# A change to a kernel

A Trainium2 kernel in Tile. Each change is traced through the code before it is run; then its result is given, and at the end why.

## The inputs

From the reference program:

~~~python
D_MODEL = 1024
BATCH = 1
SEQ = 512
DEPTH = 1
CHUNK = 64
LEFT_CHUNKS = 8
BAND = (LEFT_CHUNKS + 1) * CHUNK
N_HEADS = 8
HEAD_DIM = 64
ATTN_W = N_HEADS * HEAD_DIM
CONV_W = D_MODEL // 2
CONV_K = 3
MAX_REL_PAST = 256
NUM_REL = (CHUNK - 1) + MAX_REL_PAST + 1
PLE_DIM = 256
N_GROUPS = 4
EXPERTS_PER_GROUP = 8
N_EXPERTS = N_GROUPS * EXPERTS_PER_GROUP
TOP_K = 2
D_EXPERT = 512
BLK = 128
EPS = 1e-6
IN_WIDTHS = [ATTN_W, ATTN_W, ATTN_W, CONV_W, CONV_W, CONV_W, D_MODEL, D_MODEL]
IN_TOTAL = sum(IN_WIDTHS)
SPLITS = [int(v) for v in np.cumsum(IN_WIDTHS)[:-1]]
DEPTH_2 = 2
N_META = 16
N_A_LAYERS = DEPTH_2 // 2
N_B_LAYERS = DEPTH_2 - N_A_LAYERS
POOL_WINDOWS = (2, 4, 8, 16)
N_POOL_GROUPS = len(POOL_WINDOWS)
POOL_GROUP_DIM = D_MODEL // N_POOL_GROUPS
N_Q_HEADS = D_MODEL // HEAD_DIM
N_KV_HEADS = max(1, N_Q_HEADS // 8)
GROUP = N_Q_HEADS // N_KV_HEADS
ATTN_DIM = N_Q_HEADS * HEAD_DIM
KV_DIM = N_KV_HEADS * HEAD_DIM
WINDOW = 128
BLOCK = 128
N_BUCKETS = 32
def setup_inputs(seed=0):
    out = dict(first_inputs(seed))
    for name, value in second_inputs(seed + 1).items():
        if name != "x":
            out[name + "_2"] = value
    return out
def setup_inputs(seed=0):
    import zlib
    import numpy as np
    out = dict(_drawn_inputs(seed))
    spreads = {}
    factors = {'g_q': 6.283,
     'g_k': 4.637,
     'b_group': 41.143,
     'b_router': 3.684,
     'g_ple': 30.944,
     'b_ple_gate': 32.838,
     'b_k_2': 51.991,
     'b_q_2': 5.808,
     'sinks_2': 8.0}
    for name, (base, spread) in spreads.items():
        noise = np.random.default_rng([zlib.crc32(name.encode()), seed]).standard_normal(out[name].shape)
        drawn = base * np.exp(spread * noise) if base else spread * noise
        out[name] = __import__('jax').numpy.asarray(drawn.astype(out[name].dtype))
    for name, factor in factors.items():
        out[name] = (out[name] * factor).astype(out[name].dtype)
    return out
~~~

## The kernel

This version passes the check below. Parts that the changes do not touch are left out, as marked.

~~~python
import math
from collections import deque
from contextlib import ExitStack
import numpy as np
import concourse.bass as bass
import concourse.tile as tile
from concourse import mybir
from concourse.masks import make_identity
F32 = mybir.dt.float32
F32R = mybir.dt.float32r
F16 = mybir.dt.float16
BF16 = mybir.dt.bfloat16
I32 = mybir.dt.int32
AF = mybir.ActivationFunctionType
OP = mybir.AluOpType
AX = mybir.AxisListType
P = 128
D = 1024
S = 512
NT = S // P
KC = D // P
EPS = 1e-6
NEG = -1e30
N_META = 16
L2 = S + N_META
HALF = L2 // 2
D_FF = 2816
FC = D_FF // P
N_E = 32
U = 2048
SL = 64
WIDE = {"wide": 6, "wide2": 2}
TURN = 2
# ... lines 34 to 39 stand in the diff
def bcast(ap, n):
    return bass.AP(tensor=ap.tensor, offset=ap.offset, ap=[[0, n]] + [list(x) for x in ap.ap])
class Rows:
    def __init__(self, net, ats):
        self.net, self.nc, self.ats = net, net.nc, ats
    def choose(self, j):
        n = len(self.ats)
        if j == 0:
            self.one = self.net.picks.tile([P, NT, 2, SL], F32, tag="one", name="one", bufs=2)[:, :, :n]
        self.nc.vector.tensor_tensor(self.one[:, :, j], self.net.slot[:, None, :].to_broadcast([P, NT, SL]),
                                     self.ats[j][:, :, None].to_broadcast([P, NT, SL]), OP.is_equal)
    def gather(self, k0):
        n = len(self.ats)
        if k0 % 4 == 0:
            self.ps = self.net.tmp()[:, :4 * n * SL].rearrange("p (k a) -> p k a", k=4)
        for k in range(k0, k0 + 2):
            for t in range(NT):
                self.nc.tensor.matmul(self.ps[:, k % 4], self.net.n2[t][:, k * P:(k + 1) * P],
                                      self.one[:, t].rearrange("p j s -> p (j s)"), start=t == 0, stop=t == NT - 1)
    def split(self, k0):
        n = len(self.ats)
        if k0 == 0:
            self.x = self.net.pw.tile([P, 2, KC, 2 * SL], F32R, tag="xT", name="xT", bufs=2)[:, :n]
        x = self.x[:, :, k0:k0 + 4].rearrange("p j k a -> p k j a")
        self.net.split(x[:, :, :, :SL], x[:, :, :, SL:], self.ps.rearrange("p k (j s) -> p k j s", j=n))
class Block:
    def __init__(self, net, pool, rows, j, si, y2):
        self.net, self.nc, self.pool = net, net.nc, pool
        self.rows, self.j, self.si, self.y2 = rows, j, si, y2
        self.ps, self.sb, self.py = [None, None], [None, None], None
    def mm(self, i, k0, w, n=4):
        if k0 == 0:
            self.ps[i] = self.net.acc()
        for r in range(n):
            for k, x in enumerate(w(r)):
                kc = k0 + r
                self.nc.tensor.matmul(self.ps[i], self.rows.x[:, self.j, kc], x, start=kc + k == 0, stop=kc == KC - 1 and k == 1)
    def evac(self, i):
        sb = self.sb[i] = self.pool.tile([P, 4, P], F32, tag="gu", name="gu")
        self.nc.scalar.copy(sb.rearrange("q fc p -> q p fc"), self.ps[i].rearrange("q (p fc) -> q p fc", fc=4))
    def fold(self, i):
        if i == 0:
            self.pt = self.net.tmp()
        for fc in range(4):
            c0 = 256 * i + SL * fc
            self.nc.tensor.matmul(self.pt[:, c0:c0 + SL], self.sb[i][:, fc], self.net.sel, start=True, stop=True)
    def silu(self):
        self.hd = self.pool.tile([P, 256], F32, tag="hd", name="hd")
        self.nc.scalar.activation(self.hd, self.pt[:, 0:256], AF.Silu)
    def mult(self):
        self.nc.vector.tensor_tensor(self.hd, self.pt[:, 256:512], self.hd, OP.mult)
# ... lines 91 to 98 stand in the diff
                for k, x in enumerate(w(fc - f0, slice(512 * hf, 512 * hf + 512))):
                    self.nc.tensor.matmul(self.py[hf], self.hT[:, fc], x, start=fc + k == 0, stop=fc == 3 and k == 1)
    def add(self):
        self.ys = self.pool.tile([SL, D], F32, tag="ys", name="ys")
        for hf in range(2):
            y = self.ys[:, 512 * hf:512 * hf + 512]
            self.nc.scalar.copy(y, self.py[hf][SL:, :])
            self.nc.vector.tensor_tensor(y, self.py[hf][:SL, :], y, OP.add)
    def scatter(self):
        return self.nc.gpsimd.indirect_dma_start(
            out=self.y2, out_offset=bass.IndirectOffsetOnAxis(ap=self.si(), axis=0), in_=self.ys, in_offset=None,
            bounds_check=2 * S - 1, oob_is_err=False)
class Net:
    def __init__(self, ctx, tc, a):
        self.ctx, self.tc, self.nc, self.a = ctx, tc, tc.nc, a
        nc = self.nc
        pool = lambda name, bufs, **k: ctx.enter_context(tc.tile_pool(name=name, bufs=bufs, **k))
        self.const = pool("const", 1)
        self.small = pool("small", 4)
        self.ps = pool("ps", 1, space=bass.MemoryType.PSUM)
        self.dram = pool("scratch", 1, space=bass.MemoryType.DRAM)
        self.wp = pool("wp", 1)
        self.keep = pool("keep", 1, reuse_waits="tile")
        self.front = ExitStack()
        self.wide = self.front.enter_context(tc.tile_pool(name="wide", bufs=1, reuse_waits="tile"))
        self.n_ = 0
        self.wr, self.wn, self.raw_wide, self.cut_wide = 0, 0, (0,), (0,)
        c = self.const
        self.ident = c.tile([P, P], F32, name="ident")
        make_identity(nc, self.ident)
        self.mhalf = c.tile([P, 8], F32, name="mhalf")
        nc.gpsimd.memset(self.mhalf, -0.5)
        self.eps = c.tile([P, 8], F32, name="eps")
        nc.gpsimd.memset(self.eps, EPS)
        self.h = self.rows()
    def rows(self):
        x = []
        for _ in range(2):
            self.n_ += 1
            y = self.keep.tile([P, 2 * D], F32, tag="h", bufs=2, name=f"h{self.n_}")
            x += [y[:, :D], y[:, D:]]
        return x
    def acc(self, name="acc"):
        self.n_ += 1
        return self.ps.tile([P, 512], F32, tag="acc", bufs=6, name=f"{name}{self.n_}")
    def tmp(self, name="tmp"):
        self.n_ += 1
        return self.ps.tile([P, 512], F32, tag="tmp", bufs=2, name=f"{name}{self.n_}")
    def load(self, src, shape):
        ra, rb = shape
        assert ra * rb <= U
        self.n_ += 1
        at = self.raw_wide[self.wr % len(self.raw_wide)]
        if at == 1:
            raw = self.slab8()
        elif at == 2:
            raw = self.keep.tile([P, 4 * L2], F32, tag="y", bufs=2, name=f"raw{self.n_}")
        elif at == 3:
            raw = self.keep.tile([P, 2 * D], F32, tag="h", bufs=2, name=f"raw{self.n_}")
        else:
            raw = self.wp.tile([P, U], F32, tag="raw", bufs=2, name=f"raw{self.n_}")
        raw = raw[:, :ra * rb]
        self.wr += 1
        self.nc.sync.dma_start(raw.rearrange("p (a b) -> p a b", a=ra), src)
        step = min(ra, U // 2 // rb)
        return raw, shape, step, [None] * -(-ra // step)
    def slab8(self, tag="wide"):
        self.n_ += 1
        return self.wide.tile([P, U], F32, tag=tag, bufs=WIDE[tag], name=f"{tag}{self.n_}")
    def pair(self, tag="wide"):
        return [self.slab8(tag).bitcast(F32R).rearrange("p (a b) -> p a b", a=4) for _ in range(2)]
    def conv(self, w, i):
        raw, (ra, rb), step, parts = w
        k = min(step, ra - i * step)
        self.n_ += 1
        if self.cut_wide[self.wn % len(self.cut_wide)]:
            x = self.slab8("wide2").bitcast(F32R)
            t = [x[:, :U // 2], x[:, U // 2:]]
        else:
            t = [self.wp.tile([P, U // 2], F32R, tag=tag, bufs=4, name=f"{tag}{self.n_}") for tag in ("whi", "wlo")]
# ... lines 179 to 188 left out
    def parts(self, w):
        return lambda r, cs=slice(None): [x[:, r % w[2], cs] for x in w[3][r // w[2]]]
# ... lines 191 to 202 left out
    def rstd(self, ss, rows, n, eps=True, out=None):
        r = self.small.tile([P, 8], F32, tag="rstd", bufs=8, name="rstd")[:rows, :n] if out is None else out
# ... lines 205 to 213 left out
    def gain(self, pool, src, rows=P, tag="gain", bufs=2):
# ... lines 215 to 218 left out
    def to_feature(self, x, rows, to, col):
        nc = self.nc
        for q in range(2):
            ps = self.tmp()
# ... lines 223 to 227 left out
    def mixer(self):
        nc, tc, a = self.nc, self.tc, self.a
        nT2 = [self.pair() for _ in range(2)]
        nT = lambda kc, cs=slice(None): [x[:, kc % 4, cs] for x in nT2[kc // 4]]
# ... lines 232 to 234 left out
        with tc.tile_pool(name="mx_e", bufs=2, reuse_waits="tile") as pe:
# ... lines 236 to 238 left out
            gm = [self.acc() for _ in range(2)]
            for t in range(NT):
# ... lines 241 to 249 left out
                for hf in range(2):
                    cs = slice(512 * hf, 512 * hf + 512)
# ... lines 252 to 255 left out
        at = ExitStack()
# ... lines 257 to 275 left out
        def tok_group(c0, halves=None, first=None):
            ps = [self.acc() for _ in range(NT)]
            for u in range(2):
# ... lines 279 to 281 left out
                for j0 in range(0, 4, n):
                    for t in range(NT):
                        for j in range(j0, j0 + n):
                            kc = 4 * u + j
                            self.mm3(ps[t], nT(kc, slice(t * P, (t + 1) * P)), w(j), kc == 0, kc == KC - 1)
# ... lines 287 to 290 left out
        def qk(j, dst, ps):
            x4 = pa.tile([P, NT, S], F32, tag="PT", name="x4", bufs=1)
            out = []
            for t in range(NT):
# ... lines 295 to 303 left out
                def turn(t=t, x=x):
                    pst = self.tmp()
# ... lines 306 to 314 left out
        for t, ps in enumerate(tok_group(1024, ks)):
            nc.vector.tensor_tensor(vt[:, t], ps, bb[:, 2], OP.add)
        rel = a["rel1"]
        for h in range(8):
# ... lines 319 to 323 left out
            for t in range(NT):
                n = P * (t + 1)
                pss = self.tmp()
# ... lines 327 to 336 left out
                pst = self.tmp()
# ... lines 338 to 341 left out
            pso = self.tmp()
# ... lines 343 to 346 left out
        def feat_group(c0):
            w = self.weight(w_in[:, :, c0:c0 + 256], (8, 256))
            out = []
            for m in range(2):
                ps = self.acc()
                for kc in range(KC):
                    self.mm3(ps, w(kc, slice(m * P, (m + 1) * P)), nT(kc),
# ... lines 354 to 384 left out
        for g in range(4):
# ... lines 386 to 391 left out
            for nm, c0, bc in (("a", 3072, 24), ("c", 4096, 32)):
                w = self.weight(w_in[:, :, c0 + 256 * g:c0 + 256 * (g + 1)], (8, 256))
                for m in range(2):
                    ps = self.acc()
                    for kc in range(KC):
                        self.mm3(ps, w(kc, slice(m * P, (m + 1) * P)), nT(kc),
# ... lines 398 to 402 left out
            for nm, wsrc, src in (("a", w_pa, ya), ("c", w_pc, yc)):
                w = self.weight(wsrc[:, :, 256 * g:256 * (g + 1)], (4, 256))
                for m in range(2):
                    ps = self.acc()
                    for kc in range(4):
                        self.mm3(ps, w(kc, slice(m * P, (m + 1) * P)), [x[:, kc] for x in src],
# ... lines 409 to 413 left out
    def head(self):
# ... lines 415 to 418 left out
        ps = [self.acc() for _ in range(NT)]
# ... lines 420 to 441 left out
    def out_tile(self, t, k0, k1):
        if k0 == 0:
            self.po = self.acc()
# ... lines 445 to 453 left out
    def logit_rows(self, t):
        nT = self.nT[:, t % 2]
        for q in range(2):
            ps = self.tmp()
# ... lines 458 to 461 left out
    def logits(self, t):
        nT = self.nT[:, t % 2]
        ps = self.acc()
# ... lines 465 to 468 left out
    def logits_out(self, t):
        ps = self.acc()
# ... lines 471 to 486 left out
    def embed(self):
        for u in range(2):
            ps = self.acc().rearrange("p (k b) -> p k b", k=2)
# ... lines 490 to 495 left out
        for hf in range(2):
            for t in range(NT):
                ps = self.acc()
# ... lines 499 to 502 left out
    def warm(self, n):
        ps = self.acc()
# ... lines 505 to 510 left out
        before = pe.tile([P, P], BF16, name="before", bufs=1)
        nc.vector.tensor_scalar(before, iof, 0.0, None, op0=OP.is_gt)
        ones = pe.tile([P, P], BF16, name="ones", bufs=1)
        nc.vector.memset(ones, 1.0)
        slot = self.slot = pr.tile([P, SL], F32, name="slot", bufs=1)
        nc.gpsimd.iota(slot, pattern=[[1, SL]], base=1, channel_multiplier=0, allow_small_or_imprecise_dtypes=True)
# ... lines 517 to 519 left out
        tokv = self.tokv = pr.tile([P, 2, NT], F32, name="tokv", bufs=1)
        nc.gpsimd.iota(tokv, pattern=[[S, 2], [P, NT]], base=1, channel_multiplier=1,
                       allow_small_or_imprecise_dtypes=True)
        self.ones, self.before, self.rank = ones, before, rank
    def route(self):
        nc, pe, pr, lg, rank = self.nc, self.rt, self.pr, self.lg, self.rank
        ones, before, slot, tokv = self.ones, self.before, self.slot, self.tokv
        V, G = nc.vector, nc.gpsimd
        T = lambda shape, name: pe.tile([P] + shape, F32, name=name, bufs=1)
        bc = lambda x, n: x[:, :, None].to_broadcast([P, NT, n])
        gl, el = lg[:, :, 0:4], lg[:, :, 4:36]
        gm, w1_ = T([NT], "gm"), T([NT, 4], "w1_")
        em, g1, first = T([NT, N_E], "em"), T([NT, 4], "g1"), T([3, NT], "first")
        oh = self.oh = [pr.tile([P, NT, N_E], F32, name=f"oh{k}", bufs=1) for k in range(2)]
        top = [T([NT], "top0"), T([NT], "top1")]
        mem = pe.tile([P, NT, N_E], BF16, name="mem", bufs=1)
        def pick(ts):
            n = ts.stop - ts.start
            bc = lambda x, m: x[:, ts, None].to_broadcast([P, n, m])
            rk = lambda m: rank[:, None, :m].to_broadcast([P, n, m])
            def first_of(x, to, best, at, m):
                V.tensor_reduce(best[:, ts], x, AX.X, OP.max)
                yield
                if n == 1:
                    V.scalar_tensor_tensor(to, x, best[:, ts], rk(m), op0=OP.is_equal, op1=OP.mult)
                else:
                    V.tensor_tensor(to, x, bc(best, m), OP.is_equal)
                    yield
                    V.tensor_tensor(to, to, rk(m), OP.mult)
                yield
                V.tensor_reduce(at[:, ts], to, AX.X, OP.max)
                yield
                V.tensor_tensor(to, rk(m), bc(at, m), OP.is_equal)
                yield
            g, e = g1[:, ts], em[:, ts]
            yield from first_of(gl[:, ts], g, gm, first[:, 2], 4)
            V.tensor_scalar(g, g, -1.0, -NEG, op0=OP.add, op1=OP.mult)
            yield
            V.tensor_tensor(e.rearrange("p t (g e) -> p t g e", g=4), el[:, ts].rearrange("p t (g e) -> p t g e", g=4),
                            g[:, :, :, None].to_broadcast([P, n, 4, 8]), OP.add)
            yield
            for k in range(2):
                o = oh[k][:, ts]
                yield from first_of(e, o, top[k], first[:, k], N_E)
                if k == 0:
                    V.scalar_tensor_tensor(e, o, NEG, e, op0=OP.mult, op1=OP.add)
                    yield
            V.tensor_tensor(mem[:, ts], oh[0][:, ts], oh[1][:, ts], OP.add)
        chains = [pick(slice(0, 2)), pick(slice(2, 3)), pick(slice(3, 4))]
        def turns(n, k):
            for _ in range(n):
                for x in chains[:k]:
                    next(x, None)
        turns(3, 1)
        turns(10, 2)
        yield
        turns(20, 3)
        pps = self.tmp()
        pv = pps.rearrange("p (a b) -> p a b", b=N_E)
        for t in range(NT):
            for u in range(t + 1):
                nc.tensor.matmul(pv[:, t], before if u == t else ones, mem[:, u], start=u == 0, stop=u == t)
        for u in range(NT):
            nc.tensor.matmul(pv[:, NT], ones, mem[:, u], start=u == 0, stop=u == NT - 1)
        at = self.at = pr.tile([P, NT, N_E], F32, name="at", bufs=1)
        V.scalar_tensor_tensor(at, pv[:, 0:NT], 1.0, mem, op0=OP.add, op1=OP.mult)
        cnt = pe.tile([P, N_E], F32, name="cnt", bufs=1)
        V.tensor_copy(cnt, pv[:, NT])
        self.cnt = cnt
        yield
        vv = pe.tile([P, 2, NT, N_E], F16, name="vv", bufs=1)
        pos = []
        for k in range(2):
            t1 = pe.tile([P, NT, N_E], F32, tag="t1", name="t1")
            G.tensor_tensor(t1, at, oh[k], OP.mult)
            pos.append(T([NT], f"pos{k}"))
            V.tensor_reduce(pos[k], t1, AX.X, OP.add)
            G.tensor_tensor(vv[:, k], oh[k], bc(tokv[:, k], N_E), OP.mult)
        sm = [x.rearrange("p t e -> p (t e)").bitcast(F16).rearrange("p (t s) -> p t s", t=NT) for x in (em, t1)]
        for k in range(2):
# ... lines 600 to 606 stand in the diff
                                 stop=k == 1 and t == NT - 1)
        self.si = pr.tile([SL, N_E], I32, name="si", bufs=1)
        self.indices(pe, ips[:SL, :N_E], self.si, N_E)
        yield
        V.tensor_tensor(w1_, gl, bc(gm, 4), OP.subtract)
        nc.scalar.activation(w1_, w1_, AF.Exp)
        den = T([NT], "den")
        V.tensor_reduce(den, w1_, AX.X, OP.add)
        e2, w = T([NT], "e2"), self.w
        V.tensor_tensor(e2, top[1], top[0], OP.subtract)
        nc.scalar.activation(e2, e2, AF.Exp)
        dd = T([NT], "dd")
        V.scalar_tensor_tensor(dd, e2, 1.0, den, op0=OP.add, op1=OP.mult)
        V.reciprocal(w[0], dd)
        V.tensor_tensor(w[1], w[0], e2, OP.mult)
        yield
        ex = self.ex = pr.tile([P, N_E], F32, name="ex", bufs=1)
        ex2 = T([N_E], "ex2")
        G.tensor_scalar(ex, cnt, float(SL), None, op0=OP.is_gt)
        for b in range(2 * SL, S, SL):
            G.tensor_scalar(ex2, cnt, float(b), None, op0=OP.is_gt)
            G.tensor_tensor(ex, ex, ex2, OP.add)
        tot = T([1], "tot")
        V.tensor_reduce(tot, ex, AX.X, OP.add)
        self.toti = pr.tile([P, 1], I32, name="toti", bufs=1)
        V.tensor_copy(self.toti, tot)
    def indices(self, pool, v, si, n):
        V = self.nc.vector
        f = pool.tile([SL, N_E], F32, tag="ixf", name="ixf")[:, :n]
        V.tensor_scalar(f, v, 0.0, 4096.0, op0=OP.is_equal, op1=OP.mult)
        V.scalar_tensor_tensor(si, v, -1.0, f, op0=OP.add, op1=OP.add)
    def moe(self):
        nc, tc, a = self.nc, self.tc, self.a
        pr = self.picks = self.pr
        self.w = [self.const.tile([P, NT], F32, name=f"wch{k}") for k in range(2)]
        y2 = self.dram.tile([2 * S, D], F32, name="y2")
        sel = self.sel = pr.tile([P, SL], F32, name="sel")
        src = {"g": a["w1"], "u": a["w3"], "d": a["w2"]}
        raws, ready = deque(), deque()
        todo = deque(range(6 * N_E))
        def load():
            if todo:
                e, i = divmod(todo.popleft(), 6)
                nm, u = "gud"[i // 2], i % 2
                rows, cols = (KC, 512) if nm in "gu" else (4, D)
                v = src[nm][e].rearrange("(p k) n -> p k n", k=rows)
                raws.append(self.load(v[:, u * rows // 2:(u + 1) * rows // 2], (rows // 2, cols)))
        def conv(i=None):
            if i != 1:
                self.conv(raws[0], 0)
            if i != 0:
                w = raws.popleft()
                self.conv(w, 1)
                load()
                ready.append(self.parts(w))
        with tc.manual_schedule():
            self.route_consts()
            nc.vector.tensor_tensor(sel, self.ident[:, :SL], self.ident[:, SL:], OP.add)
            self.wr, self.wn, self.raw_wide, self.cut_wide = 0, 0, RAW_WIDE, CUT_WIDE
            self.out_tile(0, 0, KC)
            for _ in range(8):
                load()
            conv()
            self.out_tile(1, 0, KC)
            self.logit_rows(0)
            self.out_tile(2, 0, KC)
            self.logit_rows(1)
            self.logits(0)
            load()
            conv()
            self.out_tile(3, 0, KC)
            self.logits_out(0)
            self.logit_rows(2)
            self.logits(1)
            self.logits_out(1)
            self.logits(2)
            self.logits_out(2)
            self.logit_rows(3)
            route = self.route()
            next(route)
            self.logits(3)
            self.logits_out(3)
            self.warm(WARM_ROUTE)
            load()
            load()
            load()
            next(route)
            pairs = [Rows(self, [self.at[:, :, e + j] for j in range(2)]) for e in range(0, N_E, 2)]
            for x in pairs[:2]:
                for j in range(2):
                    x.choose(j)
            self.mx.close()
            es = ExitStack()
            pw = self.pw = es.enter_context(tc.tile_pool(name="moew", bufs=1, reuse_waits="tile"))
            conv()
            for k0 in (0, 4):
                pairs[0].gather(k0)
                pairs[0].gather(k0 + 2)
                pairs[0].split(k0)
        blk = [Block(self, pw, pairs[e // 2], e % 2, lambda e=e: self.si[:, e:e + 1], y2) for e in range(N_E)]
        scat = []
        def finish(b):
            b.add()
            st = b.scatter()
            for o in scat:
                tc.declare_no_dep(st.ins, o.ins, reason="each slot has a row of its own")
            scat.append(st)
        def expert(e):
            b = blk[e]
            nxt = pairs[e // 2 + 1] if e + 2 < N_E else None
            k0 = 4 * (e % 2)
            w = ready.popleft
            more = (lambda: next(route, None)) if e == 0 else (lambda: None)
            b.mm(0, 0, w())
            more()
            if e:
                conv()
            if e and e != TURN:
                finish(blk[e - 1])
            b.mm(0, 4, w())
            conv()
            b.evac(0)
            b.mm(1, 0, w())
            b.fold(0)
            conv()
            conv()
            more()
            if e == N_E - 1:
                self.embed_load()
                self.h = self.rows()
                for t in range(NT):
                    nc.sync.dma_start(self.h[t], self.hd[t * P:(t + 1) * P])
                self.tail.st.tick(2)
            b.mm(1, 4, w())
            b.evac(1)
            b.silu()
            if nxt:
                nxt.gather(k0)
            b.fold(1)
            b.mult()
            if e + 1 < N_E:
                conv(0)
            b.hid_split()
            if nxt:
                nxt.gather(k0 + 2)
            more()
            if e + 1 < N_E:
                conv(1)
            if nxt:
                nxt.split(k0)
# ... lines 757 to 763 stand in the diff
            more()
        with tc.manual_schedule():
            for e in range(TURN):
                expert(e)
            finish(blk[TURN - 1])
        n_more = nc.values_load(self.toti[0:1, 0:1], min_val=0, max_val=15)
        with tc.If(n_more > 0):
            self.more_blocks(n_more, pw, y2)
        with tc.manual_schedule():
            for e in range(TURN, N_E):
                expert(e)
            self.wproj = [self.embed_weight(hf) for hf in range(2)]
            finish(blk[-1])
            y = [self.keep.tile([P, 4 * L2], F32, tag="y", bufs=2, name=f"proj{i}") for i in range(2)]
            proj = self.proj = [y[t // 2][:, D * (t % 2):D * (t % 2) + D] for t in range(NT)]
            self.embed()
        es.close()
        self.front.close()
        return y2, proj
    def more_blocks(self, n_more, pw, y2):
        nc, tc, a = self.nc, self.tc, self.a
        V = nc.vector
        es = ExitStack()
        pe = es.enter_context(tc.tile_pool(name="more", bufs=1, reuse_waits="tile"))
        T = lambda shape, name: pe.tile([P] + shape, F32, name=name)
        j = T([1], "mj")
        V.memset(j, 0.0)
        io = T([N_E], "mio")
        nc.gpsimd.iota(io, pattern=[[1, N_E]], base=0, channel_multiplier=0, allow_small_or_imprecise_dtypes=True)
        cum = T([N_E], "mcum")
        V.tensor_copy(cum[:, 0:1], self.ex[:, 0:1])
        for e in range(1, N_E):
            V.tensor_tensor(cum[:, e:e + 1], cum[:, e - 1:e], self.ex[:, e:e + 1], OP.add)
        with tc.For_i(0, n_more, 1):
            le, ej, oe, fb = T([N_E], "mle"), T([1], "mej"), T([N_E], "moe_"), T([1], "mfb")
            V.tensor_scalar(le, cum, j, None, op0=OP.is_le)
            V.tensor_reduce(ej, le, AX.X, OP.add)
            V.tensor_scalar(oe, io, ej, None, op0=OP.is_equal)
            V.tensor_tensor(le, cum, self.ex, OP.subtract)
            V.tensor_tensor(le, le, oe, OP.mult)
            V.tensor_reduce(fb, le, AX.X, OP.add)
            V.tensor_tensor(fb, j, fb, OP.subtract)
            V.tensor_scalar(fb, fb, float(SL), float(SL), op0=OP.mult, op1=OP.add)
            V.tensor_scalar(j, j, 1.0, None, op0=OP.add)
            eji = pe.tile([P, 1], I32, name="meji")
            V.tensor_copy(eji, ej)
            on, at, val = self.rt.tile([P, NT, N_E], F32, tag="t1", name="mon"), T([NT], "mat"), T([2, NT], "mval")
            one = oe[:, None, :].to_broadcast([P, NT, N_E])
            V.tensor_tensor(on, self.at, one, OP.mult)
            V.tensor_reduce(at, on, AX.X, OP.add)
            V.tensor_scalar(at, at, fb, None, op0=OP.subtract)
            for k in range(2):
                V.tensor_tensor(on, self.oh[k], one, OP.mult)
                V.tensor_reduce(val[:, k], on, AX.X, OP.add)
            V.tensor_tensor(val, val, self.tokv, OP.mult)
            V.tensor_tensor(val[:, 0], val[:, 0], val[:, 1], OP.add)
            si = pe.tile([SL, 1], I32, name="msi")
            x = Rows(self, [at])
            x.choose(0)
            b = Block(self, pw, x, 0, lambda: si[:, 0:1], y2)
            ips = self.tmp()
            for t in range(NT):
                nc.tensor.matmul(ips[:SL, 0:1], x.one[:, t, 0], val[:, 0, t:t + 1], start=t == 0, stop=t == NT - 1)
            self.indices(pe, ips[:SL, 0:1], si, 1)
            e = nc.values_load(eji[0:1, 0:1], engines=(mybir.EngineType.SP,), min_val=0, max_val=N_E - 1)
            def part(src):
                raw = pe.tile([P, 512], F32, tag="mraw", name="mraw")
                w = [pe.tile([P, 512], F32R, tag=f"mw{i}", name=f"mw{i}") for i in range(2)]
                nc.sync.dma_start(raw, src)
                self.split(w[0], w[1], raw)
                return w
            W = {"g": a["w1"], "u": a["w3"], "d": a["w2"]}
            for k0 in (0, 4):
                x.gather(k0)
                x.gather(k0 + 2)
                x.split(k0)
            for i, nm in enumerate("gu"):
                v = W[nm][bass.ds(e, 1)].rearrange("o (p kc) c -> p (o kc) c", kc=KC)
                for kc in range(KC):
                    w = part(v[:, kc])
# ... lines 844 to 850 left out
            for fc in range(4):
                w = [part(v[:, fc, 512 * hf:512 * hf + 512]) for hf in range(2)]
                b.down(fc, lambda r, cs: w[cs.start // 512], 1)
# ... lines 854 to 862 left out
class Clock:
    LAG, GRAIN = 0.14, 16
    def __init__(self):
        self.at, self.floor, self.cur = {}, 0.0, 0.0
        self.tiles, self.rings = {}, {}
    def reset(self):
        self.at, self.floor, self.cur = {}, 0.0, 0.0
# ... lines 870 to 874 left out
    def add(self, t, bufs=None):
# ... lines 876 to 879 left out
        if bufs is not None:
# ... lines 881 to 884 left out
        self.tiles[t.name] = np.full((2, n // self.GRAIN + 1), free)
# ... lines 886 to 894 left out
        at = np.array([x.offset % row if row > 1 else 0])
# ... lines 896 to 911 left out
    def start(self, eng, ins, outs):
        return self.first(eng, *[[p for p in map(self.part, x) if p is not None] for x in (ins, outs)])
    def op(self, eng, dur, ins, outs, late=0.0, chain=False):
        ins, outs = [[p for p in map(self.part, x) if p is not None] for x in (ins, outs)]
        t = self.first(eng, ins, [] if chain else outs)
        self.at[eng] = end = t + dur
# ... lines 918 to 951 left out
class Engine:
    def __init__(self, real, name, clock):
        self.real, self.name, self.clock, self.ident = real, name, clock, None
    def __getattr__(self, m):
        f = getattr(self.real, m)
        def call(*a, **k):
            if self.ident is not None and k.get("start", True) and a[0].shape[0] == P and a[0].shape[-1] >= P:
# ... lines 959 to 963 left out
    def warm(self, a):
        c, ident = self.clock, self.ident
        wait = c.start("tensor", a[1:], []) - c.start("tensor", [], a[:1])
        if wait > IDLE:
            out = a[0][:, :P]
            for _ in range(int(WARM * wait / 0.107)):
# ... lines 970 to 973 left out
        self.real, self.bufs, self.clock = real, bufs, clock
    def tile(self, *a, bufs=None, **k):
        bufs = bufs or self.bufs
# ... lines 977 to 986 left out
class Stream:
    RING, RAW = 4, 2
    def __init__(self, net, nc, clock):
        self.net, self.nc, self.pool, self.clock = net, nc, net.wp, clock
        self.units, self.order = [], []
        self.raw, self.left, self.live, self.ready = {}, {}, {}, {}
        self.todo = deque()
        self.n_load = self.n_conv = self.n_take = self.n_free = self.low = 0
    def unit(self, src, ra, rb, by="row", fix=None):
        n = -(-ra * rb // (U // 2))
        cut = []
        for i in range(n):
            if by == "row":
                k = -(-ra // n)
                cut.append((slice(i * k, min(ra, (i + 1) * k)), slice(0, rb)))
            else:
                k = rb // n
                cut.append((slice(0, ra), slice(i * k, (i + 1) * k)))
# ... lines 1005 to 1023 left out
    def tick(self, n=1):
        for _ in range(n):
# ... lines 1026 to 1030 left out
    def fill(self):
        c = self.clock
        while self.todo:
            eng, key, _ = self.todo[0]
# ... lines 1035 to 1047 left out
        at = [rs.start] if self.units[u][3] else None
# ... lines 1049 to 1073 left out
    def take(self, n):
        out = []
        for _ in range(n):
# ... lines 1077 to 1081 left out
    def free(self, parts):
        for p in parts:
            assert self.live.pop(self.n_free) is p
            self.n_free += 1
        self.pump()
class Rest:
    def __init__(self, net, out):
        self.net, self.tc, self.a, self.out = net, net.tc, net.a, out
# ... lines 1090 to 1095 left out
        self.rings, self.n_acc, self.held = {}, 0, None
        self.st = Stream(net, self.nc, self.clock)
        self.halves = [slice(0, 256), slice(256, L2)]
# ... lines 1099 to 1125 left out
    def turn(self):
        if self.st.low:
            self.st.fill()
        while self.sides and min(self.sides)[0] <= self.clock.now and (
                self.held is None or self.n_acc - self.held <= 4):
# ... lines 1131 to 1135 left out
    def main(self, *gens):
        for g in gens:
            self.clock.cur = self.clock.now
            for _ in g:
                self.turn()
    def until(self, *what):
        while not all(k in self.done for k in what):
# ... lines 1143 to 1161 left out
    def acc(self):
        place = self.claim("acc", 6)
        self.n_acc += 1
        return self.net.acc(), place.append
    def tmp(self):
        place = self.claim("tmp", 2)
        return self.net.tmp(), place.append
    def main_acc(self):
        if self.held is None:
            self.held = self.n_acc
        ps, place = self.acc()
# ... lines 1173 to 1176 left out
    def tile(self, tag, bufs, shape, dt=F32):
        self.n_ += 1
        return self.pool.tile(shape, dt, tag=tag, bufs=bufs, name=f"{tag}_{self.n_}")
# ... lines 1180 to 1207 left out
    def post_add(self, parts, rows, hs, g, done=None, ends=()):
        V = self.V
        sums = [self.square(x, rows) if s is None else s for _, x, s in parts]
# ... lines 1211 to 1215 left out
        for cs, x, _ in parts:
            V.scalar_tensor_tensor(x, x, r, g[:rows, cs], op0=OP.mult, op1=OP.mult)
            V.tensor_tensor(hs[:rows, cs], x, hs[:rows, cs], OP.add)
            if done is not None:
# ... lines 1220 to 1223 left out
    def pre(self, tile, g):
        hs, rows, col = tile
# ... lines 1226 to 1234 left out
        for q in range(2):
            yield from self.room("tmp", 2)
            v, end = self.tmp()
# ... lines 1238 to 1244 left out
            if g is None:
# ... lines 1246 to 1272 left out
    def combine(self, y2):
# ... lines 1274 to 1279 left out
        for t in range(NT):
# ... lines 1281 to 1283 left out
            for q in range(2):
                cs = slice(512 * q, 512 * q + 512)
# ... lines 1286 to 1292 left out
    def features(self, t):
        h = self.net.h[t]
        s = self.square(h, P)
        for q in range(2):
            yield from self.room("tmp", 2)
            v, end = self.tmp()
# ... lines 1299 to 1305 left out
        self.net.rstd(s, P, 1, out=self.rg[:, t:t + 1])
        self.mark(("n", t))
        yield
    def gate(self, then):
        for hf in range(2):
            self.until(("n", 0))
            w = []
            for ts in ((0,), (1,), (2, 3)) if hf == 0 else ((0,), (1,), (2,), (3,)):
                self.until(*[("n", t) for t in ts])
                self.held = self.n_acc
                banks = [self.acc() for _ in ts]
                for kc in range(KC):
                    if len(w) <= kc // 2:
                        w += self.st.take(1)
                    for t, (ps, _) in zip(ts, banks):
# ... lines 1321 to 1330 left out
    def gate_out(self, t, hf, ps, end):
        cs = slice(512 * hf, 512 * hf + 512)
# ... lines 1333 to 1363 left out
    def bands(self):
        own, other = [self.tile("kt", 2, [P, L2]) for _ in range(2)]
# ... lines 1366 to 1370 left out
    def pool_tile(self, tile, prev, before, gains):
        nc, V = self.nc, self.V
        hs, rows, col = tile
        if rows == P and self.proj is not None:
            yield ("h", col // P, 1)
        yield ("begun",)
        if before is not None:
# ... lines 1378 to 1381 left out
        keep = self.slab()[:rows]
# ... lines 1383 to 1390 left out
        if prev is not None:
# ... lines 1392 to 1394 left out
        for q in range(2):
            yield from self.room("tmp", 2)
            ps, end = self.tmp()
            for j in range(4):
                kc = 4 * q + j
                g = kc // 2
                ks = slice(kc * P, (kc + 1) * P)
# ... lines 1402 to 1413 left out
        for q in range(2):
            yield from self.room("acc", 6)
            ps, end = self.acc()
# ... lines 1417 to 1422 left out
            parts.append((slice(512 * q, 512 * q + 512), ps[:rows], None))
        self.mark(("c", col))
        yield
        yield from self.post_add(parts, rows, hs, gains[0], ends=ends)
        yield from self.pre(tile, gains[1])
        self.mark(("f0", col))
# ... lines 1429 to 1432 left out
    def up(self, f0, f1, cols, act):
        for f in range(f0, f1):
# ... lines 1435 to 1440 left out
            for cs in cols:
# ... lines 1442 to 1444 left out
                for w in (wg, wu):
                    pss.append(self.acc())
                    yield from self.chain(pss[-1][0][:, :n], [([x[:, kc] for x in w], [x[:, kc, cs] for x in self.x])
                                                              for kc in range(KC)])
                if cs is cols[-1]:
# ... lines 1450 to 1472 left out
    def plan_down(self, lay, f0, f1):
        wdn = self.a["w_down"][lay].rearrange("(fc p) n -> p fc n", p=P)
        for dq in range(4):
            self.st.add(self.st.unit(wdn[:, f0:f1, 256 * dq:256 * dq + 256], f1 - f0, 256, "col"))
    def down(self, f0, f1, cols, act, yT, first):
        for c in range(KC):
            w, = self.st.take(1)
            for cs in cols:
                ps = self.main_acc()[:, :cs.stop - cs.start]
                for f in range(f0, f1):
                    self.reach(act, f, cs)
                    self.mm3(ps, [x[:, f - f0] for x in w], [x[:, cs] for x in act[f]], f == f0, f == f1 - 1)
                    yield
                if cs is cols[-1]:
                    self.st.free([w])
                y = yT[c // 4].rearrange("p (a b) -> p a b", a=4)[:, c % 4, cs]
                if first:
                    self.nc.scalar.copy(y, ps)
                else:
                    self.V.tensor_tensor(y, ps, y, OP.add)
                self.held = None
    def plan_down_tokens(self, lay, f0, f1):
        wdn = self.a["w_down"][lay].rearrange("(fc p) n -> p fc n", p=P)
        for hf in range(2):
            for u in range(f0, f1, 4):
                v = min(u + 4, f1)
                self.st.add(self.st.unit(wdn[:, u:v, 512 * hf:512 * hf + 512], v - u, 512))
    def down_tokens(self, f0, f1, act, yt, first, last):
        for hf in range(2):
            cs = slice(512 * hf, 512 * hf + 512)
            nh = (f1 - f0) // 2
            by_tile = last is not None and hf == 1
            ps = {} if by_tile else {t: self.main_acc() for t in range(NT)}
            def step(t, i, w):
                for k in range(2):
                    f = f0 + 2 * i + k
                    ts = slice(t * P, (t + 1) * P)
                    self.reach(act, f, ts)
                    self.mm3(ps[t], [x[:, ts] for x in act[f]], [x[:, k] for x in w],
                             f == f0, f == f1 - 1)
            def end(t):
# ... lines 1514 to 1520 left out
                if last is not None:
# ... lines 1522 to 1540 left out
    def to_window(self, tile, yT, g):
        hs, rows, col = tile
        parts, ends = [], []
        for q in range(2):
            yield from self.room("acc", 6)
            ps, end = self.acc()
# ... lines 1547 to 1550 left out
            parts.append((slice(512 * q, 512 * q + 512), ps[:rows], None))
        yield
        yield from self.post_add(parts, rows, hs, g, ends=ends)
# ... lines 1554 to 1574 left out
    def window_consts(self):
        nc, a = self.nc, self.a
        self.kT = [self.tile("kt", 2, [P, L2]) for _ in range(2)]
# ... lines 1578 to 1594 left out
    def kv(self, cs, tiles):
# ... lines 1596 to 1598 left out
        for nm in range(2):
# ... lines 1600 to 1606 left out
            else:
                for g in range(2):
                    gs = slice(64 * g, 64 * g + 64)
# ... lines 1610 to 1615 left out
        for t, col, rows in tiles:
            ps, end = self.tmp()
# ... lines 1618 to 1624 left out
    def q(self, half):
        cs = slice(256 * half, 256 * half + 256)
# ... lines 1627 to 1639 left out
    def heads(self, t, hq, d):
# ... lines 1641 to 1643 left out
        k0 = n - P
        g = hq // 2
        hs = slice(4 * hq + d, 4 * hq + 4, 2)
# ... lines 1647 to 1654 left out
        yield from self.room("acc", 6)
        ps, end = self.acc()
# ... lines 1657 to 1685 left out
        yield from self.room("tmp", 2)
        ps, end = self.tmp()
# ... lines 1688 to 1700 left out
        yield from self.room("acc", 6)
        ps, end = self.acc()
        vp = self.vt[NT] if t == 0 else self.vt[t - 1]
        gs = slice(64 * g, 64 * g + 64)
# ... lines 1705 to 1717 left out
    def o_proj(self, ts, bo, then):
        ss, mix = {}, None
        for hf in range(2):
            cs = slice(512 * hf, 512 * hf + 512)
            w = self.st.take(4)
            for t in ts:
                self.until(*[("a", t, i, d) for i in range(4) for d in range(2)])
                if mix is None:
# ... lines 1726 to 1740 left out
    def plan(self):
        self.plan_rows(self.a["w_ple_gate"], self.scaled("gp"))
        for lay, plan_down in ((0, self.plan_down), (1, self.plan_down_tokens)):
# ... lines 1744 to 1746 left out
            for f0, f1 in self.groups:
                for f in range(f0, f1, 2):
                    self.plan_up(lay, f)
                plan_down(lay, f0, f1)
# ... lines 1751 to 1757 left out
    def run(self, y2, proj):
        nc, a, net, st = self.nc, self.a, self.net, self.st
# ... lines 1760 to 1763 left out
        for nm, bufs in (("ps", 1), ("small", 4), ("keep", 1), ("wp", 1)):
# ... lines 1765 to 1772 left out
        H, Q, F = self.halves, [slice(0, 256), slice(256, S)], [slice(0, S)]
        self.state, self.proj = {}, proj
        g = []
        def begin():
            yield ("pool",)
            self.means = [self.tile("big", 2, [P, D], F32R) for _ in range(2)]
# ... lines 1779 to 1784 left out
        if y2 is not None:
# ... lines 1786 to 1794 left out
        if y2 is not None:
            self.main(self.gate(then))
        else:
            self.mark(("y", 1))
            for _ in range(2):
# ... lines 1800 to 1803 left out
        self.until(("f0", 0), ("f0", P))
# ... lines 1805 to 1807 left out
        self.until(("f0", 2 * P), ("f0", 3 * P), ("f0", S))
# ... lines 1809 to 1811 left out
        yT = [self.ybuf() for _ in range(2)]
        self.main(self.down(0, 8, H, act, yT, True))
        act = {}
        self.main(self.up(8, 16, H, act), self.down(8, 16, H, act, yT, False))
        act = {}
        self.main(self.up(16, 22, H, act), self.down(16, 22, H[1:], act, yT, False))
# ... lines 1818 to 1820 left out
        self.main(self.down(16, 22, H[:1], act, yT, False))
# ... lines 1822 to 1825 left out
        self.oT = [self.act4() for _ in range(2)]
        self.scores = [x[:, i] for x in [self.big().rearrange("p (a k b) -> p a k b", a=2, k=2) for _ in range(2)]
# ... lines 1828 to 1830 left out
        rows = [(t, P * t, P) for t in range(NT)] + [(NT, S, N_META)]
        self.main(self.kv(H[1], rows[2:]))
        for _ in range(4):
# ... lines 1834 to 1837 left out
        def after(t, m, s0, s1):
            yield from self.post_add([(slice(0, 512), m[:, :512], s0), (slice(512, D), m[:, 512:], s1)], P,
# ... lines 1840 to 1849 left out
        yt = [self.ybuf() for _ in range(2)]
# ... lines 1851 to 1855 left out
        def last(t, y, hf):
            cs = slice(512 * hf, 512 * hf + 512)
            ss[t, hf] = self.square(y[:, cs], P)
            if hf:
                rows = slice(t * P, (t + 1) * P)
                self.side(self.post_add([(slice(0, 512), y[:, :512], ss[t, 0]), (slice(512, D), y[:, 512:], ss[t, 1])],
# ... lines 1862 to 1913 left out
        net = Net(ctx, tc, a)
        net.mixer()
        net.head()
        net.tail = Rest(net, out)
        net.tail.gp = net.const.tile([P, KC], F32, name="gplec")
# ... lines 1919 to 1932 left out
~~~

## The check

Each version is built for the chip and then run in the instruction-level simulator with its race detector on. The run must end, and the outputs must be finite and agree with the reference within bounds. A version can fail by a data race, a semaphore race, a deadlock, NaN or inf, wrong values, a read of memory that it has not written, or a refusal by the build. The simulator fills memory that was never written with NaN and refuses most reads of bytes that still belong to an earlier tile. Tile gives a tile its slot at its first write; tiles of one tag take their slots in the order in which the code first writes them, while other ready work may be reordered; a deadlock over slots is found when the kernel is built.

## Change 1, to the kernel above

~~~diff
--- before.py
+++ after.py
@@ -34,6 +34,7 @@
 AHEAD, LOW, HURRY = 0.5, 2, 3.0
 WARM_ROUTE = 48
 WARM_FIRST = 22
+BUSY = 5
 IDLE, WARM = 0.5, 0.5
 RAW_WIDE = (1, 1, 1, 1, 0, 0, 2, 2, 3, 3, 1, 1)
 CUT_WIDE = (1, 1, 0, 0, 0, 0)
@@ -91,8 +92,12 @@
     def hid_split(self):
         self.hT = self.pool.tile([P, 4, 2 * SL], F32R, tag="hT", name="hT")
         self.net.split(self.hT[:, :, :SL], self.hT[:, :, SL:], self.hd.rearrange("p (a b) -> p a b", a=4))
+    def busy(self, n, w):
+        self.py = [self.net.acc() for _ in range(2)]
+        for i in range(n):
+            self.nc.tensor.matmul(self.py[i % 2], self.rows.x[:, self.j, 0], w(0, slice(0, 512))[0], start=True, stop=True)
     def down(self, f0, w, n=2):
-        if f0 == 0:
+        if self.py is None:
             self.py = [self.net.acc() for _ in range(2)]
         for fc in range(f0, f0 + n):
             for hf in range(2):
@@ -600,7 +605,7 @@
             for t in range(NT):
                 G.tensor_scalar(sm[k][:, t], slot, pos[k][:, t:t + 1], None, op0=OP.is_equal)
         yield
-        ips = self.tmp()
+        ips = self.acc()
         for k in range(2):
             for t in range(NT):
                 nc.tensor.matmul(ips[:SL, :N_E], sm[k][:, t], vv[:, k, t], start=k + t == 0,
@@ -757,7 +762,9 @@
             if k0 and e + 3 < N_E:
                 for j in range(2):
                     pairs[e // 2 + 2].choose(j)
-            b.down(0, w())
+            wd = w()
+            b.busy(BUSY, wd)
+            b.down(0, wd)
             if e + 1 < N_E:
                 conv()
             b.down(2, w())
~~~

### Trace

1. The hunks, in order.
- `BUSY = 5`: a new constant.
- `Block.busy`: takes two PSUM tiles of tag "acc" (bufs=6, one bank each) into `self.py`. It issues n matmuls with start and stop set, reading `rows.x[:, j, 0]` (tag "xT") and one weight part.
- `Block.down`: the allocation test changes from `f0 == 0` to `self.py is None`.
- `route`: `ips` moves from tag "tmp" (bufs=2) to tag "acc" (bufs=6).
- `expert`: the weight is popped into `wd`, then `busy(5, wd)` and `down(0, wd)` run.

2. Weight queue. `w = ready.popleft` is called once for `wd`, as it was once for `down(0, w())`. The pops per expert stay at six: four `mm` calls and two `down` calls. `parts` returns a plain lambda, so the extra call in `busy` consumes nothing.

3. Are the operands of the busy matmul legal?
- A "d" unit has shape (2, 1024), so step = min(2, 1024 // 1024) = 1, with two parts.
- `w(0, slice(0, 512))[0]` is `x[:, 0, 0:512]` of part 0, shape [128, 512], F32R. `down` reads the same operand at fc=0, hf=0, k=0.
- The stationary operand `rows.x[:, j, 0]` is [128, 128] F32R, which `mm` uses at kc=0.
- The contraction is 128 and the output is [128, 512] fp32, one bank. The operands are legal.

4. Who has written those bytes? The weight part comes from `conv` before it enters `ready`. For x, the tag "xT" has bufs=2. Pair p holds one slot, and pair p+1 is written into the other by `nxt.split(0)` in the even expert. Pair p+2 is first written by `split(0)` in expert 2p+2, after busy of expert 2p+1 in code order. The new last read of pair p's x therefore precedes the reuse of its slot, and the release waits on that reader.

5. Do the dummy results leak?
- Trips i=0..4 write py[0], py[1], py[0], py[1], py[0], each with start=True.
- `down(0)` then has `start=fc + k == 0`, true at fc=0, k=0 for each hf. That matmul writes 128 partitions by 512 columns, the whole bank.
- The Trainium skill, page "PSUM — Partial Sum Buffer", states that a first matmul clears the bits of the bank and overwrites, and that matmuls complete in program order. The dummy data is gone before accumulation.
- `down(2)` finds `py` set and continues with start false.

6. `down` in `more_blocks`. A fresh `Block` has `py = None`. The call fc=0 allocates and fc=1..3 reuse, which matches the earlier `f0 == 0` behaviour. The loop body is traced once.

7. The "acc" ring. Each expert takes four tiles: ps[0], ps[1], py[0], py[1]. That count is unchanged. `busy` writes py[0] first and then py[1], the same order `down` had.

The `next(route)` calls give the position of `ips`:
- The first call stops after `turns(10, 2)`, and the second stops after `cnt`.
- In expert 0, the first `more()` runs the `sm` segment.
- The second `more()`, after `mm(1, 0)` and `fold(0)`, runs the `ips` segment.
- The third runs the weights, and the fourth runs `ex`.

Numbering expert 0's acc tiles by first write gives:
- a0 = ps0, a1 = ps1, a2 = ips, a3 and a4 = py of expert 0.
- Expert 1: a5 = ps0, a6 = ps1, a7 and a8 = py.
- `more_blocks`: a9, a10, a11, a12; expert 2: a13, a14, a15, a16.

8. Does any tile need a slot whose reader comes later?
- a2: at that point a0 is evacuated and a1 is open. Earlier tiles (`warm`, `logits`) have their users earlier in the code.
- a6 needs one of a0..a5 free. a0 was freed by `evac(0)` of expert 0.
- a7 and a8 follow a1 and a2. a1 is freed by `evac(1)`, and a2 by `indices`, which follows its matmuls at once.
- a9 and a10, `ps` of `more_blocks`, follow a3 and a4, read by `finish(blk[0])` in expert 1.
- a11 and a12 are `py` of `more_blocks`: a11 follows a5 and a12 follows a6, both evacuated in expert 1.
- Middle trip e: ps0 is written while py of e-1 is live. `finish(blk[e-1])` comes before `mm(1, 0)`. At most about four tiles are live out of six.
- `finish(blk[TURN-1])` empties py of expert 1 before the `If`.
- Last trip, e=31: py is read by `finish(blk[-1])` before `embed`. No slot cycle arises.

9. The "tmp" ring, before the change. In expert 0 the order was `pt` (fold(0)), `ips`, then the gather tile of `nxt.gather(0)`. The gather tile followed `pt` two places back, although `pt` is still read by `mult` after `gather`. Since that version passes, the slot comes from whichever one is free, there the one `ips` released.

10. The "tmp" ring, after the change. The order is `pt`, then the gather tile, as in every later expert.
- Expert 0: before it, `pairs[0].gather(0)` and `gather(4)` each take a tile (`k0 % 4 == 0`), freed by `split`. `pt` takes one slot and the gather tile the other.
- Expert 1: `pt` follows `pt` of expert 0, last read by `mult`. Its gather tile follows the one read by `nxt.split(0)`.
- Each predecessor's readers lie earlier in the code, so two slots suffice under either a ring or a free pool.

11. The `ips` accumulation in its new bank. The region is `ips[:SL, :N_E]`, 64 partitions by 32 columns. `start=k + t == 0` clears the bits, and eight matmuls accumulate. `indices` reads only that region. The bank is its own, so the start does not disturb the open group of ps[1], which sits between `mm(1, 0)` and `mm(1, 4)` in another live tile. The shape [P, 512] is the same as for "tmp", so PSUM stays at 6 + 2 = 8 banks.

12. Neighbours on TensorE. Before busy come `gather(k0 + 2)` matmuls into a tmp bank, and after it come the `down` matmuls. All are full-row matmuls, so the row-tile collision does not apply. Busy needs only x, `wd` and two acc slots. `down` needs `wd` and those slots too, at the same queue position, so no new wait on later work appears. The body of `conv` at lines 179 to 188 is left out and untouched.

13. Weighing. No fault was found. The riskiest new access is the dummy write into `py`, which could pollute the down projection. It is closed by `start=fc + k == 0` over the full bank. The second risk is the extra acc tile, closed by `self.indices(pe, ips[:SL, :N_E], ...)` releasing it at once. The forecast is a pass.

Verdict before the run: it passes the check (chance of passing: 88 in 100).

### Result

The version passed the check.

## Why change 1 passed

A near version deadlocked:

~~~text
DeadlockException: Deadlock detected!
Tile tmp324_3195 (needed by I-3196, InstMatmult from kernel.py::611) is waiting for a slot of tag 'tmp' of pool 'ps' (bufs=2); all of that tag's slots are held by tmp315_3152, tmp317_3170.
Tile raw329_3253 (needed by I-3254, InstDMACopy from kernel.py::167) is waiting for a slot of tag 'y' of pool 'keep' (bufs=2); all of that tag's slots are held by raw263_2682, raw264_2684.
If the tiles on a line above must be live at the same time, raise bufs= for their tag or give some of them another tag.
  line 1936, in kernel: with tile.TileContext(nc) as tc:
~~~

From that version to this one:

~~~diff
--- before.py
+++ after.py
@@ -35,5 +35,5 @@
 WARM_ROUTE = 48
 WARM_FIRST = 22
-BUSY = 6
+BUSY = 5
 IDLE, WARM = 0.5, 0.5
 RAW_WIDE = (1, 1, 1, 1, 0, 0, 2, 2, 3, 3, 1, 1)
@@ -606,5 +606,5 @@
                 G.tensor_scalar(sm[k][:, t], slot, pos[k][:, t:t + 1], None, op0=OP.is_equal)
         yield
-        ips = self.tmp()
+        ips = self.acc()
         for k in range(2):
             for t in range(NT):
@@ -732,6 +732,4 @@
             conv()
             b.evac(0)
-            if nxt:
-                nxt.gather(k0)
             b.mm(1, 0, w())
             b.fold(0)
@@ -749,5 +747,5 @@
             b.silu()
             if nxt:
-                nxt.gather(k0 + 2)
+                nxt.gather(k0)
             b.fold(1)
             b.mult()
@@ -755,4 +753,6 @@
                 conv(0)
             b.hid_split()
+            if nxt:
+                nxt.gather(k0 + 2)
             more()
             if e + 1 < N_E:
~~~

The change could most easily have broken in the PSUM slot rings. Tag "tmp" has `bufs=2`. The rule is the message's: a tile waits when every slot of its tag is held, and more tiles that must be live at once need a larger `bufs=` or another tag.

In the near version `nxt.gather(k0)` stood before `b.mm(1, 0, w())`, so its tmp tile was opened first and stayed live until `nxt.split(k0)`. `b.fold(0)` then opened `pt`, live until `b.mult()`. In expert 0 the next `more()` ran `ips = self.tmp()`, a third tile, whose matmuls precede `b.fold(1)` and `nxt.gather(k0 + 2)` in the code. Line 611 of that version is the matmul into `ips[:SL, :N_E]`, so tmp324_3195 is `ips`. The holders tmp315_3152 and tmp317_3170 are the gather tile and `pt`, the two tmp tiles opened before it, with the acc tile of `b.mm(1, 0, w())` numbered between them. The wait of raw329_3253 on tag 'y' likely follows from that stall. The build gave no program.

This version opens the gather tile after `b.silu()` and takes `ips = self.acc()`, so only `pt` and the gather tile are live on "tmp". On "acc", with six slots, `self.indices` releases `ips` at once. In the earlier passing kernel `ips = self.tmp()` held because `indices` released it before the gather tile was written. Either edit alone likely avoids the deadlock; no run of the early gather with `acc` is shown. The dummy writes of `busy` are overwritten through `start=fc + k == 0`.

On a chip. No chip run of this version is shown, and a pass in the simulator leaves that open.

The trace in hindsight. Two phrases are too wide: step 10 gives every later expert a gather tile and step 12 puts `gather(k0 + 2)` before every `busy`, but `nxt` is None in experts 30 and 31, which gather nothing. That only lowers the count on "tmp". Steps 8 to 10 decided it: they counted live tiles on "acc" and "tmp", and step 9 placed `ips` between `pt` and the gather tile, the spot where the near version needed a third slot. Step 5 closed the dummy writes, though the last step ranked them above the slot count. Step 8 rested on left-out bodies of `warm` and `logits` for their users, and step 12 noted the left-out part of `conv`. The pass settles that no slot cycle forms when the kernel is built and, for the simulator, that `busy` does not alter the values.

To carry over. When a change moves a PSUM tile to another tag or moves the call that first writes one, list in code order each tile of that tag from first write to last read, including tiles opened inside a resumed generator. Check that the number that must be live at once never exceeds `bufs`.
